# A change to a kernel

A Trainium2 kernel in raw Bass. Each change is traced through the code before it is run; then its result is given, and at the end why.

## The inputs

From the reference program:

~~~python
D_MODEL = 1024
BATCH = 1
SEQ = 256
DEPTH = 2
GRID_W = 64
CTX_LEN = 256
N_MIXERS = 2
N_ATTN_LAYERS = (DEPTH + 1) // 2
N_POOL_LAYERS = DEPTH // 2
N_MOD = 6
N_HEADS = 8
HEAD_DIM = 64
V_DIM = 2 * HEAD_DIM
ROPE_THETA = 10000.0
Q_BLOCK = 128
POOL_WINDOWS = (2, 4, 8, 16)
N_POOL_GROUPS = 4
POOL_GROUP_DIM = D_MODEL // N_POOL_GROUPS
N_EXPERTS = 32
N_EXPERT_GROUPS = 4
EXPERTS_PER_GROUP = N_EXPERTS // N_EXPERT_GROUPS
TOP_K = 2
D_EXPERT = D_MODEL // 2
MOE_BLOCK = 256
NORM_EPS = 1e-6
kernel_name = 'hybrid_diffattn_pool_moe_dit'
_drawn_inputs = setup_inputs
def setup_inputs(seed: int = 0) -> dict:
    key = jax.random.key(seed)
    ks = jax.random.split(key, 26)
    f32 = jnp.float32
    D = D_MODEL
    G = POOL_GROUP_DIM
    def nrm(k, shape, scale):
        return jax.random.normal(k, shape, f32) * scale
    return {
        'x': nrm(ks[0], (BATCH, SEQ, D), 1.0),
        'c': nrm(ks[1], (BATCH, D), 1.0),
        'ctx': nrm(ks[2], (BATCH, CTX_LEN, D), 1.0),
        'c_ctx': nrm(ks[3], (D,), 1.0),
        'ada_w': nrm(ks[4], (DEPTH, D, N_MOD * D), 0.5 * D ** -0.5),
        'ada_b': nrm(ks[5], (DEPTH, N_MOD * D), 0.01),
        'norm1_g': 1.0 + nrm(ks[6], (DEPTH, D), 0.05),
        'norm2_g': 1.0 + nrm(ks[7], (DEPTH, D), 0.05),
        'attn_w_in': nrm(ks[8], (N_ATTN_LAYERS, D, 3 * D), D ** -0.5),
        'attn_w_out': nrm(ks[9], (N_ATTN_LAYERS, N_HEADS * V_DIM, D), (N_HEADS * V_DIM) ** -0.5),
        'attn_q_gain': 1.0 + nrm(ks[10], (N_ATTN_LAYERS, HEAD_DIM), 0.05),
        'attn_k_gain': 1.0 + nrm(ks[11], (N_ATTN_LAYERS, HEAD_DIM), 0.05),
        'attn_lq1': nrm(ks[12], (N_ATTN_LAYERS, HEAD_DIM), 0.1),
        'attn_lk1': nrm(ks[13], (N_ATTN_LAYERS, HEAD_DIM), 0.1),
        'attn_lq2': nrm(ks[14], (N_ATTN_LAYERS, HEAD_DIM), 0.1),
        'attn_lk2': nrm(ks[15], (N_ATTN_LAYERS, HEAD_DIM), 0.1),
        'attn_sub_gain': 1.0 + nrm(ks[16], (N_ATTN_LAYERS, V_DIM), 0.05),
        'pool_w_in': nrm(ks[17], (N_POOL_LAYERS, D, D), D ** -0.5),
        'pool_w_group': nrm(ks[18], (N_POOL_LAYERS, N_POOL_GROUPS, G, G), G ** -0.5),
        'pool_scale': 1.0 + nrm(ks[19], (N_POOL_LAYERS, D), 0.1),
        'pool_w_out': nrm(ks[20], (N_POOL_LAYERS, D, D), D ** -0.5),
        'router_w': nrm(ks[21], (D, N_EXPERTS), D ** -0.5),
        'router_b': nrm(ks[22], (N_EXPERTS,), 0.01),
        'moe_w_gate': nrm(ks[23], (DEPTH, N_EXPERTS, D, D_EXPERT), D ** -0.5),
        'moe_w_up': nrm(ks[24], (DEPTH, N_EXPERTS, D, D_EXPERT), D ** -0.5),
        'moe_w_down': nrm(ks[25], (DEPTH, N_EXPERTS, D_EXPERT, D), D_EXPERT ** -0.5),
    }
def setup_inputs(seed=0):
    import zlib
    import numpy as np
    out = dict(_drawn_inputs(seed))
    spreads = {}
    factors = {'attn_q_gain': 5.665, 'attn_lq2': 8.0, 'router_b': 3.139}
    for name, (base, spread) in spreads.items():
        noise = np.random.default_rng([zlib.crc32(name.encode()), seed]).standard_normal(out[name].shape)
        drawn = base * np.exp(spread * noise) if base else spread * noise
        out[name] = jnp.asarray(drawn.astype(out[name].dtype))
    for name, factor in factors.items():
        out[name] = (out[name] * factor).astype(out[name].dtype)
    return out
~~~

## The kernel

This version passes the check below. Parts that the changes do not touch are left out, as marked.

~~~python
import math
from contextlib import ExitStack
import numpy as np
import concourse.bass as bass
from concourse import mybir
F32 = mybir.dt.float32
BF16 = mybir.dt.bfloat16
I32 = mybir.dt.int32
ALU = mybir.AluOpType
ACT = mybir.ActivationFunctionType
AX = mybir.AxisListType.X
P = 128
D = 1024
KC = D // P
SEQ = 256
NT = SEQ // P
HEADS, HD = 8, 64
EPS = 1e-6
LAM_INIT = 0.8 - 0.6 * math.exp(-0.3 * 0)
SCALE = HD ** -0.5
NE, NG, PER_G = 32, 4, 8
FF = 512
SLOTS = 64
OVER = (2 * SEQ) // (SLOTS + 1)
GRP = 3
BODY = 2 * GRP
TURNS = NE // BODY
GW = GRP * SLOTS
WINDOWS = (2, 4, 8, 16)
PAD = max(WINDOWS) // 2
UP = SEQ + 2 * PAD
C_ID, C_TRI, C_ONES, C_SEL = 0, 128, 256, 384
C_IOTA = 512
C_STACK = C_IOTA + GW
C_W4 = C_STACK + 32
C_W32 = C_W4 + 4
C_BASE = C_W32 + 32
C_DELTA = C_BASE + 32
C_TILE = C_DELTA + 32
N_CONST = C_TILE + 8
V_C, V_N1, V_N2, V_PS, V_SUB, V_ADA = 0, 16, 32, 48, 56, 57
N_VEC = V_ADA + 64
R_QG, R_KG, R_LQ, R_RB = 0, 64, 128, 384
N_ROW = 416
OUT_SCALE = 1 - LAM_INIT
PE_BLOCKS = (0, 1, 8, 9, 10, 11)
ADA_AT = {0: 8, 2: 9, 6: 10, 8: 11}
UNIT_LOADS = ((0, 2, 9, 11), (1, 3, 8, 10), ("k", 4, 5, 6, 7))
COL_PARTS = (0, 1, 3, 4)
# ... lines 50 to 74 left out
def program(nc, x_d, ctx_d, ada_w, ada_b, w_in, w_out, pool_in, pool_grp, pool_out, router_w,
            w_gate, w_up, w_down, vec_d, row_d, const_d, rope_d, inv_n_d, out_d):
    stack = ExitStack()
    with stack:
        def sb(name, n, dt=F32):
            return stack.enter_context(nc.sbuf_tensor(name, [P, n], dt))
        def sem(name):
            return stack.enter_context(nc.semaphore(name))
        ring = sb("ring", 36864)
        X = sb("X", 2048)
        HT = sb("HT", 4096)
        KT = sb("KT", 4096)
        QT = sb("QT", 2048)
        TMP = sb("TMP", 2048)
# ... lines 89 to 96 left out
        PS = stack.enter_context(nc.psum_tensor("PS", [P, 8, 512], F32))
        def bank(i, n=1):
            return PS[:, i, :] if n == 1 else PS[:, i:i + n, :].rearrange("p b n -> p (b n)")
        ident = const[:, C_ID:C_ID + P]
        tri = const[:, C_TRI:C_TRI + P]
# ... lines 102 to 104 left out
        def unit(i):
            return ring[:, 8192 * i:8192 * (i + 1)].rearrange("p (k n) -> p k n", k=8)
        vals = ring[:, 24576:28672].rearrange("p (t n) -> p t n", t=4)
        work = 28672
        modraw = ring[:, work:work + 1024]
# ... lines 110 to 120 left out
        wmix = ring[:, work + 3072:work + 4096].rearrange("p (b n) -> p b n", b=2)
        wT = ring[:, work + 4096:work + 5120].rearrange("p (b c n) -> p b c n", b=2, c=4)
        o_sb = ring[:, work + 5120:work + 6144].rearrange("p (b n) -> p b n", b=8)
        ctx_sb = TMP[:, :].rearrange("p (t d) -> p t d", t=NT)
        hT = HT[:, :].rearrange("p (k t) -> p k t", k=KC)
        oT = HT[:, 0:2048].rearrange("p (h t) -> p h t", h=HEADS)
        h2T = HT[:, 0:2048].rearrange("p (k t) -> p k t", k=KC)
        gate_row = [TMP[:, 0:1024], TMP[:, 1024:2048], HT[:, 2048:3072], HT[:, 3072:4096]]
        kT = KT[:, :].rearrange("p (h t) -> p h t", h=HEADS)
        qT = [z.rearrange("p (h t) -> p h t", h=HEADS) for z in (QT[:, :], ring[:, work + 6144:work + 8192])]
        xn = KT[:, 0:2048].rearrange("p (t d) -> p t d", t=NT)
        slot = [ring[:, 12288 * i:12288 * (i + 1)] for i in range(3)]
# ... lines 133 to 150 left out
        def rt(i, n=64):
            return TMP[:, 64 * i:64 * i + n]
        def t2(ap):
            return ap.rearrange("p (t e) -> p t e", t=NT)
# ... lines 155 to 168 left out
        def ust(b, i, n=1):
            return stat[:, 50 + 10 * b + i:50 + 10 * b + i + n]
        def inv_z(u, m, n=1):
            return stat[:, 2 * (u % 4) + m:2 * (u % 4) + m + n]
        oss, oms = stat[:, 18:34], stat[:, 34:50]
        def col(l, what):
            c = 32 * l + 8 * what
            return cols[:, c:c + 8]
        def bias_col(i):
            l, p = divmod(i, 6)
            c = V_ADA + 8 * (4 * l + COL_PARTS.index(p))
            return vec[:, c:c + 8]
# ... lines 181 to 189 left out
        proj_done, proj_used, sq_ready, qn_ready, kq_tr, kq_in = (sem(n) for n in ("proj_done", "proj_used", "sq_ready", "qn_ready", "kq_tr", "kq_in"))
        scored, max_ready, exp_done, w_ready, w_tr, wT_ready, pv_done, o_ready, on_ready, o_tr, oT_ready = (
            sem(n) for n in ("scored", "max_ready", "exp_done", "w_ready", "w_tr", "wT_ready", "pv_done", "o_ready", "on_ready", "o_tr", "oT_ready"))
        op_done, x_upd, ssn_ready, xn_ready, nt_tr, h2_v, h2_a = (sem(n) for n in ("op_done", "x_upd", "ssn_ready", "xn_ready", "nt_tr", "h2_v", "h2_a"))
        rt_part, rt_sb, rt_logit, lg_ready, lg_exp, rt_sel, rt_cnt, routed = (sem(n) for n in ("rt_part", "rt_sb", "rt_logit", "lg_ready", "lg_exp", "rt_sel", "rt_cnt", "routed"))
# ... lines 195 to 199 left out
            def __init__(self, l):
                self.l = l
                self.gu_in = [sem(f"gu_in{l}_{i}") for i in range(3)]
                self.dn_in = [sem(f"dn_in{l}_{i}") for i in range(3)]
                (self.shifted, self.parts, self.sg_done, self.s_ready, self.xg_done, self.xs_done, self.gu_done,
                 self.silu_done, self.h_ready, self.tr_done, self.t_ready, self.dn_done, self.y_v, self.y_a, self.acc_done) = (
                    sem(f"{n}{l}") for n in ("shifted", "parts", "sg_done", "s_ready", "xg_done", "xs_done", "gu_done",
                                             "silu_done", "h_ready", "tr_done", "t_ready", "dn_done", "y_v", "y_a", "acc_done"))
                (self.ov_in, self.ov_shift, self.ov_parts, self.ov_sg, self.ov_s, self.ov_xg, self.ov_xs, self.ov_gu,
                 self.ov_silu, self.ov_h, self.ov_tr, self.ov_t, self.ov_yv, self.ov_ya) = (
                    sem(f"ov_{n}{l}") for n in ("in", "shift", "parts", "sg", "s", "xg", "xs", "gu", "silu", "h", "tr", "t", "yv", "ya"))
            def slot(self, e):
                return (e + self.l) % 3
# ... lines 213 to 216 left out
        def _(sp):
            def rows_of(w, c0, n):
                return w.rearrange("(k p) n -> p k n", p=P)[:, :, c0:c0 + n]
            def load_expert(L, e, s, freed=False):
                if freed:
                    sp.wait_ge(L.gu_done, e - 2)
                if isinstance(e, int) and e == NE - 1:
                    for part in range(2):
                        for a, w in enumerate((w_gate, w_up)):
                            sp.dma_start(gu_w[s][:, 4 * part:4 * part + 4, a, :],
                                         w[L.l, e, 512 * part:512 * part + 512].rearrange("(k p) f -> p k f", p=P)
                                         ).then_inc((L.gu_in[s], last_in)[part], 16)
                else:
                    sp.dma_start(gu_w[s][:, :, 0, :], w_gate[L.l, e].rearrange("(k p) f -> p k f", p=P)).then_inc(L.gu_in[s], 16)
                    sp.dma_start(gu_w[s][:, :, 1, :], w_up[L.l, e].rearrange("(k p) f -> p k f", p=P)).then_inc(L.gu_in[s], 16)
# ... lines 232 to 237 left out
            def load_ada(i, u):
                for half in range(2):
                    sp.dma_start(unit(u)[:, :, 512 * half:512 * half + 512],
                                 rows_of(ada_w[i // 6], D * (i % 6) + 512 * half, 512)).then_inc(unit_in[u][half], 16)
            def load_rows(i, part, u):
                w = ada_w[i // 6, 512 * part:512 * part + 512, D * (i % 6):D * (i % 6) + D]
                sp.dma_start(unit(u)[:, 4 * part:4 * part + 4, :], w.rearrange("(k p) n -> p k n", p=P)).then_inc(unit_in[u][part], 16)
# ... lines 245 to 257 left out
            for i in range(4, 8):
                for part in range(2):
                    if i == 4:
                        sp.wait_ge(proj_done, 4)
                    else:
                        sp.wait_ge(ada_acc, 2 * (i - 3) + part + 1)
                    load_rows(i, part, 2)
# ... lines 265 to 275 left out
            L = layers[0]
# ... lines 277 to 323 left out
            def inverse_root(n, ap):
                pool.wait_ge(ms_ready, n + 1)
                nc.gpsimd.tensor_tensor(ap, ap, mhalf[:, 0:ap.shape[1]], ALU.pow).then_inc(pow_done, 1)
# ... lines 327 to 335 left out
        def _(pe):
            mm, tr = nc.tensor.matmul, nc.tensor.transpose
            def ada_mm(i, u):
                if i == 0:
                    pe.wait_ge(silu_c, 1)
                else:
                    pe.wait_ge(mod_used, i)
                for half in range(2):
                    pe.wait_ge(unit_in[u][half], 16 * UNIT_LOADS[u].index(i) + 16)
                    for c in range(2):
                        for j in range(4):
                            k = 2 * j + c
                            ins = mm(PS[32 * j:32 * j + 32, half, :], ccols[:, 32 * k:32 * k + 32],
                                     unit(u)[:, k, 512 * half:512 * half + 512], start=c == 0, stop=c == 1)
                    ins.then_inc(mod_mm, 1)
            def ada_fin(i):
                if i in PE_BLOCKS:
                    n = PE_BLOCKS.index(i)
                    for half in range(2):
                        pe.wait_ge(mod_raw, 2 * n + half + 1)
                        if i % 6 in COL_PARTS:
                            for k in range(4 * half, 4 * half + 4):
                                ins = tr(PS[:, half, 128 * (k % 4):128 * (k % 4) + 128], modraw[:, P * k:P * k + P], ident)
                        else:
                            ins = mm(bank(half), sel, modraw[:, 512 * half:512 * half + 512], start=True, stop=True)
                else:
                    pe.wait_ge(ada_acc, 2 * (i - 1))
                    pe.wait_ge(mod_used, i)
                    acc = acc_of.get(i, modraw)
                    if i % 6 in COL_PARTS:
                        for k in range(KC):
                            ins = mm(PS[:, 0, k:k + 1], acc[:, P * k:P * k + P], ones[:, 0:1], start=True, stop=True)
                    else:
                        for half in range(2):
                            ins = mm(bank(half), ones, acc[:, 512 * half:512 * half + 512], start=True, stop=True)
                ins.then_inc(mod_fin, 1)
            pe.wait_ge(const_in, 16)
# ... lines 373 to 379 left out
                    ins = tr(PS[:, 4 + k % 2, P * t:P * t + P], xn0[:, t, P * k:P * k + P], ident)
                ins.then_inc(xt_x, 1)
                for t in range(NT):
                    ins = tr(PS[:, 6 + k % 2, P * t:P * t + P], ctx_sb[:, t, P * k:P * k + P], ident)
                ins.then_inc(xt_c, 1)
            for i in range(2):
                ada_mm(i, i)
                ada_fin(i)
            fin_at = {(1, 0): 2, (2, 1): 3, (5, 0): 4, (7, 0): 5, (8, 0): 6, (9, 0): 7}
            def proj(n):
                which, t, u = ("k", n, 2) if n < 4 else ("q", n - 4, 1) if n < 6 else ("v", n - 6, 0)
                if which != "k":
                    pe.wait_ge(w_in_s[which], 16)
                if n >= 2:
                    pe.wait_ge(proj_used, n - 1)
                for half in range(2):
                    if which == "k":
                        pe.wait_ge(unit_in[2][half], 16)
                    for k in range(KC):
                        if n == 0 and half == 0:
                            pe.wait_ge(h_x, KC + k + 1)
                        elif n == 2 and half == 0:
                            pe.wait_ge(h_c, KC + k + 1)
                        ins = mm(bank(4 + 2 * (n % 2) + half), hT[:, k, P * t:P * t + P],
                                 unit(u)[:, k, 512 * half:512 * half + 512], start=k == 0, stop=k == KC - 1)
                    if half == 1:
                        ins.then_inc(proj_done, 1)
                    if (n, half) in fin_at:
                        ada_fin(fin_at[n, half])
            def kq_transpose(m):
                pe.wait_ge(qn_ready, m + 1)
                if m >= 1:
                    pe.wait_ge(kq_in, m)
                for h in range(HEADS):
                    ins = tr(PS[:, 2 + h // 4, P * (h % 4):P * (h % 4) + P], qn[:, P * h:P * h + P], ident)
                ins.then_inc(kq_tr, 1)
            def scores(u):
                qt, h = divmod(u, HEADS)
                if u >= 2:
                    pe.wait_ge(exp_done, u - 1)
                else:
                    pe.wait_ge(proj_used, 9 + u)
                for m in range(2):
                    ins = mm(bank(4 + 2 * (u % 2) + m), qT[m][:, h, P * qt:P * qt + P], kT[:, h, :], start=True, stop=True)
                ins.then_inc(scored, 1)
            def turn_outputs(g):
                pe.wait_ge(on_ready, g + 1)
                if g >= 2:
                    pe.wait_ge(mod_used, 12)
                for j in range(4):
                    ins = tr(PS[:, (2, 2, 0, 1)[g], P * j:P * j + P], o_sb[:, 4 * (g % 2) + j, :], ident)
                ins.then_inc(o_tr, 1)
            for n in range(10):
                if n == 9:
                    pe.wait_ge(kq_in, 6)
                    scores(0)
                proj(n)
                if 1 <= n <= 6:
                    kq_transpose(n - 1)
            scores(1)
            def project_outputs(q):
                for h in range(HEADS):
                    ins = mm(bank(4 + q), oT[:, h, P * (q // 2):P * (q // 2) + P],
                             unit(2)[:, h, 512 * (q % 2):512 * (q % 2) + 512], start=h == 0, stop=h == HEADS - 1)
                ins.then_inc(op_done, 1)
            for u in range(16):
                if u == 15:
                    pe.wait_ge(w_in_s["o"], 16)
                    pe.wait_ge(exp_done, 15)
                    pe.wait_ge(oT_ready, 2)
                    project_outputs(0)
                pe.wait_ge(w_ready, u + 1)
                if u >= 1:
                    pe.wait_ge(wT_ready, u)
                if u in (7, 11):
                    pe.wait_ge(oT_ready, u // 4)
                for c in range(4):
                    ins = tr(PS[:, 2, P * c:P * c + P], wmix[:, u % 2, P * c:P * c + P], ident)
                ins.then_inc(w_tr, 1)
                if u < 14:
                    scores(u + 2)
                pe.wait_ge(wT_ready, u + 1)
                if u >= 1:
                    pe.wait_ge(o_ready, 2 * u)
                h = u % HEADS
                for c in range(4):
                    ins = mm(PS[:, 3, 0:128], wT[:, u % 2, c, :], vals[:, c, P * h:P * h + P], start=c == 0, stop=c == 3)
                ins.then_inc(pv_done, 1)
                if u in (6, 10, 14):
                    turn_outputs((u - 6) // 4)
                if u in ADA_AT:
                    ada_mm(ADA_AT[u], (1, 0, 1, 0)[ADA_AT[u] - 8])
                if u - 1 in ADA_AT:
                    ada_fin(ADA_AT[u - 1])
            for q in range(1, 4):
                if q == 2:
                    pe.wait_ge(exp_done, 16)
                    pe.wait_ge(oT_ready, 4)
                project_outputs(q)
                if q == 1:
                    turn_outputs(3)
            def norm_transpose(n):
                pe.wait_ge(xn_ready, 2 * n + 2)
                for k in range(KC):
                    if k >= 4:
                        pe.wait_ge((h2_v, h2_a)[k % 2], 4 * n + (k - 4) // 2 + 1)
                    for t in range(NT):
                        ins = tr(PS[:, 4 + k % 4, P * t:P * t + P], xn[:, t, P * k:P * k + P], ident)
                    ins.then_inc(nt_tr, 1)
                pe.wait_ge(h2_v, 4 * n + 4)
                pe.wait_ge(h2_a, 4 * n + 4)
            def route_products(L):
                pe.wait_ge(rw_in, 16)
                for c in range(2):
                    for j in range(4):
                        ins = mm(PS[32 * j:32 * j + 32, 0, 0:256], rw[:, 2 * j + c, :], h2T[:, 2 * j + c, :],
                                 start=c == 0, stop=c == 1)
                ins.then_inc(rt_part, 1)
                pe.wait_ge(rt_sb, L.l + 1)
                for t in range(NT):
                    ins = mm(PS[:, 1, 32 * t:32 * t + 32], part_lg[:, P * t:P * t + P],
                             const[:, C_STACK:C_STACK + 32], start=True, stop=True)
                ins.then_inc(rt_logit, 1)
                pe.wait_ge(rt_sel, L.l + 1)
                chosen = t2(rt(8))
                mm(PS[:, 2, 0:32], tri, chosen[:, 0, :], start=True, stop=True)
                mm(PS[:, 2, 32:64], ones, chosen[:, 0, :], start=True, stop=False)
                mm(PS[:, 2, 32:64], tri, chosen[:, 1, :], start=False, stop=True)
                mm(PS[:, 2, 64:96], ones, chosen[:, 0, :], start=True, stop=False)
                mm(PS[:, 2, 64:96], ones, chosen[:, 1, :], start=False, stop=True).then_inc(rt_cnt, 1)
            def accumulate_zero(start):
                z = ccols[:, :].bitcast(BF16)
                for b in range(4):
                    ins = mm(bank(b), z[:, 0:128], z[:, :], start=start, stop=not start, skip_group_check=True)
                return ins
            def gather(k0, n, dst):
                for c in range(2):
                    for t in range(NT):
                        ins = mm(PS[:, dst, GW * c:GW * c + n], xn[:, t, P * (k0 + c):P * (k0 + c) + P], s01[:, t, 0:n],
                                 start=t == 0, stop=t == NT - 1)
                return ins
            def gate_up(s, xs, j, ks):
                for k in ks:
                    for f in range(2):
                        ins = mm(PS[64 * f:64 * f + 64, 4, :], xs[:, k, SLOTS * j:SLOTS * j + SLOTS],
                                 gu_w[s][:, k, :, 256 * f:256 * f + 256], start=k == 0, stop=k == KC - 1)
                return ins
            def transposes(first):
                if first is not None:
                    for t in range(NT):
                        tr(PS[:, 5, P * t:P * t + P], sg[:, t, first:first + P], ident)
                for c in range(2):
                    ins = tr(PS[:, 5, 256 + P * c:256 + P * c + P], h_sb[:, P * c:P * c + P], ident)
                return ins
            def down(s):
                for c in range(4):
                    a, b = divmod(c, 2)
                    lhs = t_sb[:, 256 + P * b + 64 * a:256 + P * b + 64 * a + 64]
                    for f in range(2):
                        ins = mm(PS[64 * f:64 * f + 64, 6, :], lhs, dn_w[s][:, c, 512 * f:512 * f + 512],
                                 start=c == 0, stop=c == 3)
                return ins
            def combine():
                for t in range(NT):
                    for f in range(2):
                        mm(bank(2 * t + f), t_sb[:, P * t:P * t + P], y_sb[:, 512 * f:512 * f + 512], start=False, stop=False,
                           skip_group_check=True)
            def experts(L):
# ... lines 548 to 557 left out
                def step(e, c, it, last=False):
                    j, n = c % GRP, c + 1
                    pe.wait_ge(L.h_ready, e + 1)
                    transposes(None if c % 2 else SLOTS * c).then_inc(L.tr_done, 1)
                    if not last:
                        pe.wait_ge(L.gu_in[L.slot(n)], (2 * it + n // 3) * 32 + 32)
# ... lines 564 to 620 left out
            for b in range(8):
                if b >= 4:
                    pe.wait_ge(up_ready, b - 3)
                for k in range(KC):
                    ins = mm(PS[:, 4 + b % 4, 0:256], pool_w[:, k, P * b:P * b + P], h2T[:, k, :],
                             start=k == 0, stop=k == KC - 1)
                ins.then_inc(u_done, 1)
            for q in range(8):
                g, ob = divmod(q, 2)
                pe.wait_ge(d_ready, g + 1)
                if q < 4:
                    pe.wait_ge(up_ready, q + 5)
                else:
                    pe.wait_ge(y1_ready, q - 3)
                for i in range(2):
                    ins = mm(PS[:, 4 + q % 4, 0:256], grp_w[:, g, i, P * ob:P * ob + P], dT[:, 2 * g + i, :],
                             start=i == 0, stop=i == 1)
                ins.then_inc(y1_done, 1)
            pe.wait_ge(y1_ready, 8)
            pe.wait_ge(pout_in, 16)
            for q in range(4):
                for k in range(KC):
                    ins = mm(bank(q), y1T[:, k, P * (q // 2):P * (q // 2) + P],
                             pout_w[:, k, 512 * (q % 2):512 * (q % 2) + 512], start=k == 0, stop=k == KC - 1)
                ins.then_inc(po_done, 1)
# ... lines 646 to 649 left out
        def _(act):
            A = nc.scalar.activation
# ... lines 652 to 664 left out
            for t in range(NT):
                act.wait_ge(ss_ready, 2 + t)
                A(sq, x_sb[:, t, :], ACT.Square, accum_out=ss0[:, 2 + t:3 + t]).then_inc(ss_ready, 1)
            def mod_copy(i):
                n = PE_BLOCKS.index(i)
                if i >= 1:
                    act.wait_ge(mod_fin, i)
                for half in range(2):
                    act.wait_ge(mod_mm, 2 * n + half + 1)
                    nc.scalar.copy(modraw[:, 512 * half:512 * half + 512], bank(half)).then_inc(mod_raw, 1)
            for k in range(KC):
                act.wait_ge(xt_c, k + 1)
                nc.scalar.copy(hT[:, k, 256:512], PS[:, 6 + k % 2, 0:256]).then_inc(h_c, 1)
            mod_copy(0)
            mod_copy(1)
            act.wait_ge(mod_used, 2)
            act.wait_ge(h_c, KC)
            for k in range(KC):
                A(hT[:, k, 256:512], hT[:, k, 256:512], ACT.Identity, bias=col(2, 1)[:, k:k + 1],
                  scale=col(2, 0)[:, k:k + 1]).then_inc(h_c, 1)
            act.wait_ge(lam_sum, 1)
            A(lam_s, lam_s, ACT.Exp).then_inc(lam_exp, 1)
            for g, p in ((0, 2), (1, 5)):
                act.dma_start(gate_row[g], ada_b[0, D * p:D * (p + 1)].partition_broadcast(P)).then_inc(bias0_in, 16)
            def kq_copy(m):
                act.wait_ge(kq_tr, m + 1)
                src = bank(2, 2).rearrange("p (h t) -> p h t", h=HEADS)
                if m < 4:
                    ins = nc.scalar.copy(kT[:, :, P * m:P * m + P], src)
                else:
                    act.wait_ge(q_zeroed, 2)
                    for a in range(2):
                        r = slice(64 * a, 64 * a + 64)
                        ins = nc.scalar.copy(qT[a][r, :, P * (m - 4):P * (m - 4) + P], src[r])
                ins.then_inc(kq_in, 1)
            def exponentials(u):
                b = u % 2
                act.wait_ge(max_ready, u + 1)
                if u >= 2:
                    act.wait_ge(w_ready, u - 1)
                for m in range(2):
                    ins = A(probs[:, b, m, :], bank(4 + 2 * b + m), ACT.Exp, bias=ust(b, 2 + m),
                            scale=SCALE, accum_out=ust(b, 4 + m))
                ins.then_inc(exp_done, 1)
            def outputs(g):
                act.wait_ge(o_tr, g + 1)
                A(oT[:, 4 * (g % 2):4 * (g % 2) + 4, P * (g // 2):P * (g // 2) + P],
                  bank((2, 2, 0, 1)[g]).rearrange("p (j n) -> p j n", j=4), ACT.Identity,
                  scale=vec[:, V_SUB:V_SUB + 1]).then_inc(oT_ready, 1)
            for n in range(10):
                if n == 9:
                    exponentials(0)
                act.wait_ge(proj_done, n + 1)
                src = bank(4 + 2 * (n % 2), 2)
                if n >= 6:
                    nc.scalar.copy(vals[:, n - 6, :], src).then_inc(proj_used, 1)
                else:
                    if n >= 1:
                        act.wait_ge(qn_ready, n)
                    nc.scalar.copy(raw, src).then_inc(proj_used, 1)
                    act.wait_ge(proj_used, n + 1)
                    nc.scalar.square(sq, raw).then_inc(sq_ready, 1)
                if 1 <= n <= 6:
                    kq_copy(n - 1)
            for g, p in ((2, 2), (3, 5)):
                act.dma_start(gate_row[g], ada_b[1, D * p:D * (p + 1)].partition_broadcast(P)).then_inc(bias1_in, 16)
            exponentials(1)
            for u in range(16):
                act.wait_ge(w_tr, u + 1)
                if u >= 2:
                    act.wait_ge(pv_done, u - 1)
                nc.scalar.copy(wT[:, u % 2].rearrange("p c n -> p (c n)"), bank(2)).then_inc(wT_ready, 1)
                if u - 1 in ADA_AT:
                    mod_copy(ADA_AT[u - 1])
                act.wait_ge(pv_done, u + 1)
                if u >= 8 and u % 4 == 0:
                    act.wait_ge(o_tr, u // 4 - 1)
                A(o_sb[:, u % 8, :], PS[:, 3, 0:128], ACT.Identity, scale=inv_z(u, 0)).then_inc(o_ready, 1)
                if u >= 1:
                    act.wait_ge(o_ready, 2 * u)
                A(PS[:, 3, 128:256], PS[:, 3, 0:128], ACT.Square, scale=inv_z(u, 0),
                  accum_out=oss[:, u:u + 1]).then_inc(o_ready, 1)
                if u < 14:
                    exponentials(u + 2)
                if u in (6, 10, 14):
                    outputs((u - 6) // 4)
            outputs(3)
            act.wait_ge(scored, 16)
            act.dma_start(rw, router_w.rearrange("(k p) e -> p k e", p=P)).then_inc(rw_in, 16)
            act.wait_ge(oT_ready, 4)
            act.wait_ge(mod_used, 12)
            def norm_part(n, l, what):
                for t in range(NT):
                    act.wait_ge(x_upd, 4 * n + 2 * t + 2)
                    if n or t:
                        act.wait_ge(ssn_ready, 2 * n + t)
                    A(bank(0, 2), x_sb[:, t, :], ACT.Square, accum_out=ssn[:, t:t + 1]).then_inc(ssn_ready, 1)
                for k in range(1, KC, 2):
                    act.wait_ge(nt_tr, 8 * n + k + 1)
                    A(h2T[:, k, :], PS[:, 4 + k % 4, 0:256], ACT.Identity, bias=col(l, what + 1)[:, k:k + 1],
                      scale=col(l, what)[:, k:k + 1]).then_inc(h2_a, 1)
            def route_part(L):
                act.wait_ge(rt_part, L.l + 1)
                nc.scalar.copy(part_lg, PS[:, 0, 0:256]).then_inc(rt_sb, 1)
                act.wait_ge(lg_ready, L.l + 1)
                A(rt(0), rt(0), ACT.Exp).then_inc(lg_exp, 1)
            def spread(L, xs, k0, n, src):
                for c in range(2):
                    k = k0 + c
                    ins = A(xs[:, k, 0:n], PS[:, src, GW * c:GW * c + n], ACT.Identity,
                            bias=col(L.l, 3)[:, k:k + 1], scale=col(L.l, 2)[:, k:k + 1])
                return ins
            def upper_outputs(second):
                return nc.scalar.copy(y_sb[64 * second:64 * second + 64, 512:1024], PS[64:128, 6, :])
            def experts(L):
                for r in range(4):
                    act.wait_ge(L.xg_done, r + 1)
                    spread(L, xsT[0], 2 * r, GW, 7 - r % 2).then_inc(L.xs_done, 1)
                act.wait_ge(L.gu_done, 1)
                A(silu_sb, PS[:, 4, 0:256], ACT.Silu).then_inc(L.silu_done, 1)
                def step(e, c, it, last=False):
                    j = c % GRP
                    act.wait_ge(L.tr_done, e + 1)
                    a = 256 * (c % 2)
                    nc.scalar.copy(t_sb[:, a:512], PS[:, 5, a:512]).then_inc(L.t_ready, 1)
                    act.wait_ge(L.dn_done, e + 1)
                    upper_outputs(c % 2).then_inc(L.y_a, 1)
                    more = not isinstance(it, int) and j < 2
                    if more:
                        act.wait_ge(L.xg_done, (2 * it + c // 3) * 4 + 5 + 2 * j)
                        spread(L, xsT[(c // 3 + 1) % 2], 4 * j, GW, 7).then_inc(L.xs_done, 1)
                    if not last:
                        act.wait_ge(L.gu_done, e + 2)
                        act.wait_ge(L.h_ready, e + 1)
                        A(silu_sb, PS[:, 4, 0:256], ACT.Silu).then_inc(L.silu_done, 1)
                    if more:
# ... lines 801 to 809 left out
                with act.If(n_ov > 0):
                    with act.Fori(0, OVER) as i:
                        with act.If(i < n_ov):
# ... lines 813 to 817 left out
                            act.wait_ge(L.ov_tr, i + 1)
                            nc.scalar.copy(t_sb, bank(5)).then_inc(L.ov_t, 1)
                            act.wait_ge(L.dn_done, NE + i + 1)
                            upper_outputs(0).then_inc(L.ov_ya, 1)
# ... lines 822 to 825 left out
            for b in range(8):
                act.wait_ge(u_done, b + 1)
                if b < 2:
                    act.wait_ge(borders, 1)
                else:
                    act.wait_ge(d_ready, b // 2)
                nc.scalar.copy(up[:, b % 2, PAD:PAD + SEQ], PS[:, 4 + b % 4, 0:256]).then_inc(up_ready, 1)
            for q in range(8):
                act.wait_ge(y1_done, q + 1)
# ... lines 835 to 843 left out
        def _(dve):
            V = nc.vector
            linked = [0]
            def link(ins):
                linked[0] += 1
                ins.then_inc(chain, 1)
                dve.wait_ge(chain, linked[0])
# ... lines 851 to 874 left out
            def mod_use(i):
                l, p = divmod(i, 6)
                dve.wait_ge(mod_fin, i + 1)
                if i:
                    dve.wait_ge(mod_used, i)
                if p not in COL_PARTS:
                    dve.wait_ge((bias0_in, bias1_in)[l], 32)
                    g = gate_row[2 * l + (p == 5)]
                    V.tensor_tensor(g, bank(0, 2), g, ALU.add).then_inc(mod_used, 1)
                    return
                parts = bank(0, 2).rearrange("p (k j m) -> p k j m", k=KC, j=4)
                who = 2 if i < 2 else 1
                if i in PE_BLOCKS:
                    for m in range(who):
                        ins = V.reduce_sum(nt_tmp[:, 8 * m:8 * m + 8], parts[:, :, :, m], AX)
                    link(ins)
                q = COL_PARTS.index(p)
                for m in range(who):
                    to = col(2 if m else l, (1, 0, 3, 2)[q])
                    s = nt_tmp[:, 8 * m:8 * m + 8] if i in PE_BLOCKS else PS[:, 0, 0:8]
                    if q % 2 == 0:
                        ins = V.tensor_tensor(to, s, bias_col(i), ALU.add)
                    else:
                        ins = V.tensor_tensor(nt_tmp[:, 16 + 8 * m:24 + 8 * m], s, bias_col(i), ALU.add)
                if q % 2:
                    link(ins)
                    v0 = (V_N1 if q == 1 else V_N2) + 8 * l
                    for m in range(who):
                        to = col(2 if m else l, (1, 0, 3, 2)[q])
                        ins = V.scalar_tensor_tensor(to, nt_tmp[:, 16 + 8 * m:24 + 8 * m], 1.0, vec[:, v0:v0 + 8], ALU.add, ALU.mult)
                ins.then_inc(mod_used, 1)
            def accumulate(i, u):
# ... lines 907 to 909 left out
                elif i >= 3:
                    dve.wait_ge(mod_fin, i if acc_of.get(i - 1, modraw) is acc else i - 1)
                for k in range(KC):
                    if k % 4 == 0:
                        dve.wait_ge(unit_in[u][k // 4], 16 * UNIT_LOADS[u].index(i) + 16)
                    if k == 0:
                        ins = V.tensor_scalar(acc, unit(u)[:, k, :], ccols[:, 0:1], None, ALU.mult)
                    else:
                        ins = V.scalar_tensor_tensor(acc, unit(u)[:, k, :], ccols[:, 32 * k:32 * k + 1], acc, ALU.mult, ALU.add)
                    if k % 4 == 3:
                        ins.then_inc(ada_acc, 1)
                        if k == 3:
                            dve.wait_ge(ada_acc, 2 * i - 3)
                    else:
                        link(ins)
            for k in range(KC):
# ... lines 926 to 937 left out
            def kq_item(m):
                t = m if m < 4 else m - 4
                turned = m >= 4 or m < 2
                dve.wait_ge(sq_ready, m + 1)
# ... lines 942 to 945 left out
                if turned:
                    a = 0 if m >= 4 else 2
                    r4 = raw.rearrange("p (h q s n) -> p h q s n", q=2, s=2, n=16)
                    b4 = rb.rearrange("p (h q s n) -> p h q s n", q=2, s=2, n=16)
# ... lines 950 to 956 left out
                    link(V.tensor_tensor(ra, ra, rb, ALU.add))
                else:
                    link(V.tensor_tensor(ra.rearrange("p (h d) -> p h d", d=HD), raw.rearrange("p (h d) -> p h d", d=HD),
                                         rows[:, R_KG:R_KG + HD].unsqueeze(1).broadcast_to([P, 16, HD]), ALU.mult))
# ... lines 961 to 966 left out
            kq_item(0)
            accumulate(3, 1)
            kq_item(1)
            mod_use(2)
            kq_item(2)
            mod_use(3)
            kq_item(3)
            dve.wait_ge(qn_ready, 4)
            V.memset(qT[0][64:128, :, :], 0.0).then_inc(q_zeroed, 1)
            V.memset(qT[1][0:64, :, :], 0.0).then_inc(q_zeroed, 1)
            accumulate(4, 2)
            kq_item(4)
            kq_item(5)
            mod_use(4)
            for i in range(5, 8):
                accumulate(i, 2)
                if i >= 6:
                    mod_use(i - 1)
            def maxima(u):
                b = u % 2
                dve.wait_ge(scored, u + 1)
                if u >= 2:
                    dve.wait_ge(w_ready, u - 1)
                link(V.reduce_max(ust(b, 0, 2), PS[:, 4 + 2 * b:6 + 2 * b, :], AX))
                V.tensor_scalar(ust(b, 2, 2), ust(b, 0, 2), -SCALE, None, ALU.mult).then_inc(max_ready, 1)
            def mix(u):
                b = u % 2
                dve.wait_ge(exp_done, u + 1)
                if u >= 4:
                    dve.wait_ge(o_ready, 2 * (u - 3))
                link(V.reciprocal(inv_z(u, 0, 2), ust(b, 4, 2)))
                link(V.tensor_scalar(ust(b, 8), inv_z(u, 1), ust(b, 4), neglam, ALU.mult, ALU.mult))
                if u >= 2:
                    dve.wait_ge(w_tr, u - 1)
                V.scalar_tensor_tensor(wmix[:, b, :], probs[:, b, 1, :], ust(b, 8), probs[:, b, 0, :],
                                       ALU.mult, ALU.add).then_inc(w_ready, 1)
            def squares(g):
                dve.wait_ge(o_ready, 8 * (g + 1))
                V.tensor_scalar(oms[:, 4 * g:4 * g + 4], oss[:, 4 * g:4 * g + 4], OUT_SCALE ** -2 / P, EPS * OUT_SCALE ** -2,
                                ALU.mult, ALU.add).then_inc(ms_ready, 1)
            def normalise(g):
                dve.wait_ge(pow_done, 8 + g + 1)
                o = o_sb[:, 4 * (g % 2):4 * (g % 2) + 4, :]
                V.tensor_tensor(o, o, oms[:, 4 * g:4 * g + 4].unsqueeze(2).broadcast_to([P, 4, P]), ALU.mult).then_inc(on_ready, 1)
            maxima(0)
            mix(0)
            mod_use(7)
            maxima(1)
            for u in range(16):
                if u < 15:
                    mix(u + 1)
                if u in (4, 8, 12):
                    squares(u // 4 - 1)
                if u < 14:
                    maxima(u + 2)
                if u in (4, 8, 12):
                    normalise(u // 4 - 1)
                if u - 1 in ADA_AT:
                    mod_use(ADA_AT[u - 1])
            squares(3)
            normalise(3)
            def residual(g, first, wait):
                for q in range(4):
                    wait(q)
                    if g or q:
                        dve.wait_ge(x_upd, 4 * g + q)
                    half = slice(512 * (q % 2), 512 * (q % 2) + 512)
                    link(V.tensor_tensor(res_t, bank(first + q), gate_row[g][:, half], ALU.mult))
                    xs = x_sb[:, q // 2, half]
                    V.tensor_tensor(xs, xs, res_t, ALU.add).then_inc(x_upd, 1)
            def norm_part(n, l, what):
                for t in range(NT):
                    dve.wait_ge(ssn_ready, 2 * n + t + 1)
                    dve.wait_ge(x_upd, 4 * n + 2 * t + 2)
                    V.tensor_scalar(msn[:, t:t + 1], ssn[:, t:t + 1], 1.0 / D, EPS, ALU.mult, ALU.add).then_inc(ms_ready, 1)
                    dve.wait_ge(pow_done, 12 + 2 * n + t + 1)
                    V.tensor_scalar(xn[:, t, :], x_sb[:, t, :], msn[:, t:t + 1], None, ALU.mult).then_inc(xn_ready, 1)
                for k in range(0, KC, 2):
                    dve.wait_ge(nt_tr, 8 * n + k + 1)
                    V.tensor_scalar(h2T[:, k, :], PS[:, 4 + k % 4, 0:256], col(l, what)[:, k:k + 1],
                                    col(l, what + 1)[:, k:k + 1], ALU.mult, ALU.add).then_inc(h2_v, 1)
            def across(ap, n=NE):
                return ap.unsqueeze(2).broadcast_to([P, NT, n])
            def row(c, n, m=NT):
                return const[:, c:c + n].unsqueeze(1).broadcast_to([P, m, n])
            def routing(L):
                pr, pm, t, oh1, oh2, srt = (t2(rt(i)) for i in range(6))
                chosen, pd = t2(rt(8)), t2(rt(9))
                sm = rt(10, 64)
                mx, z, tm, v1, v2, v12 = (sm[:, 2 * i:2 * i + 2] for i in range(6))
                gs, gt = sm[:, 16:24].rearrange("p (t g) -> p t g", t=NT), sm[:, 24:32].rearrange("p (t g) -> p t g", t=NT)
                gsel, gm1 = sm[:, 32:40].rearrange("p (t g) -> p t g", t=NT), sm[:, 40:48].rearrange("p (t g) -> p t g", t=NT)
                ov, cum, before = rt(11, 32), rt(11, 64)[:, 32:64], rt(12, 32)
                late, tile_e, cnt = rt(12, 64)[:, 32:64], rt(7, 8), rt(6)[:, 0:32]
                dve.wait_ge(rt_logit, L.l + 1)
                lg = PS[:, 1, 0:64].rearrange("p (t e) -> p t e", t=NT)
                link(V.tensor_tensor(pr, lg, rbias[:, :].unsqueeze(1).broadcast_to([P, NT, NE]), ALU.add))
                link(V.reduce_max(mx, pr, AX))
                V.tensor_tensor(pr, pr, across(mx), ALU.subtract).then_inc(lg_ready, 1)
                dve.wait_ge(lg_exp, L.l + 1)
                link(V.reduce_sum(z, pr, AX))
                link(V.reciprocal(z, z))
                link(V.tensor_tensor(pr, pr, across(z), ALU.mult))
                for tt in range(NT):
                    for g in range(NG):
# ... lines 1072 to 1081 left out
                def g8(ap, tt):
                    return ap[:, tt].unsqueeze(2).broadcast_to([P, NG, PER_G])
                def e4(ap, tt):
                    return ap[:, tt].rearrange("p (g s) -> p g s", g=NG)
# ... lines 1086 to 1091 left out
                def first_largest(v, oh):
                    link(V.reduce_max(v, pm, AX))
                    link(V.tensor_tensor(t, pm, across(v), ALU.is_equal))
                    link(V.tensor_tensor(t, t, row(C_W32, NE), ALU.mult))
                    link(V.reduce_max(tm, t, AX))
                    link(V.tensor_tensor(oh, t, across(tm), ALU.is_equal))
# ... lines 1098 to 1123 left out
            def overflow_tiles(L):
                cum, tile_e = rt(11, 64)[:, 32:64], rt(7, 8)
                cmp = rt(0, 7 * 32).rearrange("p (i e) -> p i e", i=OVER)
                link(V.tensor_tensor(cmp, cum.unsqueeze(1).broadcast_to([P, OVER, NE]),
                                     const[:, C_TILE:C_TILE + OVER].unsqueeze(2).broadcast_to([P, OVER, NE]), ALU.is_le))
                link(V.reduce_sum(tile_e[:, 0:OVER], cmp, AX))
                link(V.tensor_copy(tile_e[:, OVER:OVER + 1], cum[:, NE - 1:NE]))
                V.tensor_copy(ov_info[:, :], tile_e[:, 0:8]).then_inc(routed, 1)
                dve.wait_ge(routed, L.l + 1)
# ... lines 1133 to 1145 left out
            def lower_outputs(second):
                return V.tensor_copy(y_sb[64 * second:64 * second + 64, 0:512], PS[0:64, 6, :])
# ... lines 1148 to 1150 left out
                def hidden(n):
                    dve.wait_ge(L.silu_done, n)
                    V.tensor_tensor(h_sb, silu_sb, PS[:, 4, 256:512], ALU.mult).then_inc(L.h_ready, 1)
                hidden(1)
                def step(e, c, it, last=False):
                    if not isinstance(it, int) and c % GRP == 0:
                        g = 2 * it + c // 3 + 1
                        V.tensor_scalar(pcur, pcur, -float(GW), None, ALU.add).then_inc(L.shifted, 1)
                        dve.wait_ge(L.shifted, g)
                        b = (c // 3 + 1) % 2 * GW
                        choose(GW, sg[:, :, b:b + GW], (L.parts, g + 1), (L.sg_done, g + 1), L.s_ready, (L.s_ready, g))
                    dve.wait_ge(L.dn_done, e + 1)
                    lower_outputs(c % 2).then_inc(L.y_v, 1)
                    if not last:
                        hidden(e + 2)
# ... lines 1166 to 1192 left out
            for g, w in enumerate(WINDOWS):
                dve.wait_ge(up_ready, 2 * g + 2)
                cur, reach, a = up, 1, 0
                while reach < w:
                    nxt = pool_sum[a]
                    back, fore = (1, 0) if reach == 1 else (reach // 2, reach // 2)
                    lo, hi = reach, UP - reach + 1
                    link(V.tensor_tensor(nxt[:, :, lo:hi], cur[:, :, lo - back:hi - back], cur[:, :, lo + fore:hi + fore], ALU.add))
# ... lines 1201 to 1209 left out
_DIRECT = ["x", "ctx", "ada_w", "ada_b", "attn_w_in", "attn_w_out", "pool_w_in", "pool_w_group", "pool_w_out",
           "router_w", "moe_w_gate", "moe_w_up", "moe_w_down"]
def kernel(**inputs):
# ... lines 1213 to 1215 left out
    def columns(v):
        return v.reshape(-1, KC, P).transpose(2, 0, 1).reshape(P, -1)
# ... lines 1218 to 1226 left out
    args = [nc.dram_tensor(f"in_{n}", v.shape, mybir.dt.from_np(v.dtype), kind="ExternalInput").ap() for n, v in arrays.items()]
    out = nc.dram_tensor("out", (1, SEQ, D), F32, kind="ExternalOutput").ap()
# ... lines 1229 to 1232 left out
~~~

## The check

Each version is built for the chip and then run in the instruction-level simulator with its race detector on. The run must end, and the outputs must be finite and agree with the reference within bounds. A version can fail by a data race, a semaphore race, a deadlock, NaN or inf, wrong values, a read of memory that it has not written, or a refusal by the build. The simulator fills memory that was never written with NaN and refuses most reads of bytes that still belong to an earlier tile.

## Change 1, to the kernel above

~~~diff
--- before.py
+++ after.py
@@ -437,6 +437,14 @@
                 if 1 <= n <= 6:
                     kq_transpose(n - 1)
             scores(1)
+            def values_product(u):
+                pe.wait_ge(wT_ready, u + 1)
+                if u >= 1:
+                    pe.wait_ge(o_ready, 2 * u)
+                h = u % HEADS
+                for c in range(4):
+                    ins = mm(PS[:, 3, 0:128], wT[:, u % 2, c, :], vals[:, c, P * h:P * h + P], start=c == 0, stop=c == 3)
+                ins.then_inc(pv_done, 1)
             def project_outputs(q):
                 for h in range(HEADS):
                     ins = mm(bank(4 + q), oT[:, h, P * (q // 2):P * (q // 2) + P],
@@ -448,6 +456,8 @@
                     pe.wait_ge(exp_done, 15)
                     pe.wait_ge(oT_ready, 2)
                     project_outputs(0)
+                if u < 14:
+                    scores(u + 2)
                 pe.wait_ge(w_ready, u + 1)
                 if u >= 1:
                     pe.wait_ge(wT_ready, u)
@@ -456,21 +466,15 @@
                 for c in range(4):
                     ins = tr(PS[:, 2, P * c:P * c + P], wmix[:, u % 2, P * c:P * c + P], ident)
                 ins.then_inc(w_tr, 1)
-                if u < 14:
-                    scores(u + 2)
-                pe.wait_ge(wT_ready, u + 1)
                 if u >= 1:
-                    pe.wait_ge(o_ready, 2 * u)
-                h = u % HEADS
-                for c in range(4):
-                    ins = mm(PS[:, 3, 0:128], wT[:, u % 2, c, :], vals[:, c, P * h:P * h + P], start=c == 0, stop=c == 3)
-                ins.then_inc(pv_done, 1)
+                    values_product(u - 1)
                 if u in (6, 10, 14):
                     turn_outputs((u - 6) // 4)
                 if u in ADA_AT:
                     ada_mm(ADA_AT[u], (1, 0, 1, 0)[ADA_AT[u] - 8])
                 if u - 1 in ADA_AT:
                     ada_fin(ADA_AT[u - 1])
+            values_product(15)
             for q in range(1, 4):
                 if q == 2:
                     pe.wait_ge(exp_done, 16)
@@ -729,13 +733,7 @@
             for g, p in ((2, 2), (3, 5)):
                 act.dma_start(gate_row[g], ada_b[1, D * p:D * (p + 1)].partition_broadcast(P)).then_inc(bias1_in, 16)
             exponentials(1)
-            for u in range(16):
-                act.wait_ge(w_tr, u + 1)
-                if u >= 2:
-                    act.wait_ge(pv_done, u - 1)
-                nc.scalar.copy(wT[:, u % 2].rearrange("p c n -> p (c n)"), bank(2)).then_inc(wT_ready, 1)
-                if u - 1 in ADA_AT:
-                    mod_copy(ADA_AT[u - 1])
+            def output_copy(u):
                 act.wait_ge(pv_done, u + 1)
                 if u >= 8 and u % 4 == 0:
                     act.wait_ge(o_tr, u // 4 - 1)
@@ -744,10 +742,20 @@
                     act.wait_ge(o_ready, 2 * u)
                 A(PS[:, 3, 128:256], PS[:, 3, 0:128], ACT.Square, scale=inv_z(u, 0),
                   accum_out=oss[:, u:u + 1]).then_inc(o_ready, 1)
+            for u in range(16):
+                act.wait_ge(w_tr, u + 1)
+                if u >= 2:
+                    act.wait_ge(pv_done, u - 1)
+                nc.scalar.copy(wT[:, u % 2].rearrange("p c n -> p (c n)"), bank(2)).then_inc(wT_ready, 1)
+                if u - 1 in ADA_AT:
+                    mod_copy(ADA_AT[u - 1])
                 if u < 14:
                     exponentials(u + 2)
+                if u >= 1:
+                    output_copy(u - 1)
                 if u in (6, 10, 14):
                     outputs((u - 6) // 4)
+            output_copy(15)
             outputs(3)
             act.wait_ge(scored, 16)
             act.dma_start(rw, router_w.rearrange("(k p) e -> p k e", p=P)).then_inc(rw_in, 16)
@@ -1013,13 +1021,13 @@
             mod_use(7)
             maxima(1)
             for u in range(16):
-                if u < 15:
-                    mix(u + 1)
-                if u in (4, 8, 12):
+                if u in (5, 9, 13):
                     squares(u // 4 - 1)
                 if u < 14:
                     maxima(u + 2)
-                if u in (4, 8, 12):
+                if u < 15:
+                    mix(u + 1)
+                if u in (5, 9, 13):
                     normalise(u // 4 - 1)
                 if u - 1 in ADA_AT:
                     mod_use(ADA_AT[u - 1])
~~~

### Trace

1. Hunks in order.
 - PE: the PV product becomes `values_product(u)` (wT, `vals`, bank 3; waits `wT_ready`, `o_ready`; raises `pv_done`).
 - PE loop: `scores(u + 2)` (banks 4-7) moves ahead of the `w_ready` wait. `values_product(u - 1)` replaces the product of `u`, so `pe.wait_ge(wT_ready, u + 1)` leaves turn `u`. `values_product(15)` follows the loop.
 - ACT: the o_sb and Square work becomes `output_copy`, run as `output_copy(u - 1)` after `exponentials(u + 2)`; `output_copy(15)` follows the loop.
 - DVE: `maxima(u + 2)` goes before `mix(u + 1)`; `squares`/`normalise` move to turns 5, 9, 13.

2. First trips: can the new order stall?
 - PE turn 0: `scores(2)` waits `exp_done` 1, met by `exponentials(0)` in the projection loop. `w_ready` 1 comes from `mix(0)`; then `w_tr` 1.
 - DVE turn 0: `maxima(2)` needs `scored` 3 and `w_ready` 1, both available. `mix(1)` needs `exp_done` 2, from `exponentials(1)`.
 - ACT turn 0: `copy` on `w_tr` 1, then `exponentials(2)` on `max_ready` 3 and `w_ready` 1.
 - PE turn 1: `scores(3)` on `exp_done` 2, `w_ready` 2, `wT_ready` 1, then `values_product(0)` gives `pv_done` 1. ACT turn 1 does `exponentials(3)` (`max_ready` 4 from DVE turn 1) and `output_copy(0)`. No cycle.

3. Do the added ADA pieces stall? PE turn 0 runs `ada_mm(8, 1)` after `mod_used` 8 from `mod_use(7)`, placed before the DVE loop. ACT turn 1 runs `mod_copy(8)`, PE turn 1 `ada_fin(8)`, DVE turn 1 `mod_use(8)`; each needs only earlier work.

4. Are scores banks and wT reused safely? `scores(u + 2)` rewrites the banks of `u` after `exp_done` u+1, and `exponentials(u)` itself waited for `maxima(u)`. `copy(u)` rewrites wT[u%2] after `pv_done` u-1, which is `values_product(u - 2)`, its last reader. Both are ordered by those waits.

5. Is bank 3 safe? `values_product(u - 1)` waits `o_ready` 2(u-1), which covers `output_copy(u - 2)` including its Square. For u=6 that is `o_ready` 10, raised by `output_copy(4)` in ACT turn 5. inv_z: `mix(u + 1)` waits `o_ready` 2(u-2), so `output_copy(u - 3)` has read the slot that is overwritten. Ordered.

6. Does the delayed normalisation fit? `squares(0)` at DVE turn 5 needs `o_ready` 8, from `output_copy(3)` in ACT turn 4. That turn needs `max_ready` 7, from DVE turn 4. `normalise(0)` then raises `on_ready` 1 after `mix(6)`. It does not depend on anything ACT does in turn 6.

7. Bank 2 at PE turn 6. The transposes `tr(PS[:, 2, P * c:P * c + P], wmix[:, u % 2, ...], ident)` write bank 2 and raise `w_tr` 7. ACT turn 6 waits `w_tr` 7 and reads it: `nc.scalar.copy(wT[:, u % 2]..., bank(2)).then_inc(wT_ready, 1)`, giving `wT_ready` 7. PE next runs `values_product(5)`, waiting only `wT_ready` 6 and `o_ready` 10, both from ACT turn 5. Then `turn_outputs(0)` waits `on_ready` 1 and, with `(2, 2, 0, 1)[0]` = 2, transposes o_sb into bank 2.
 Does another wait put ACT's copy before that write? `g >= 2` is false, so no `mod_used` wait applies. `on_ready` 1 comes from DVE turn 5 after `mix(6)`, whose waits are `exp_done` 7, `o_ready` 6 and `w_tr` 5. None implies `wT_ready` 7. Previously the turn's own product waited `wT_ready` 7 before `turn_outputs(0)`; that wait has moved to PE turn 7. So a PE write and an ACT read of the same columns of bank 2 are unordered. The Trainium skill (PSUM page) says two engines on one bank and quadrant at once raise a collision and that colliding reads return wrong data.

8. Remaining places. Turn 10, g=1, repeats the hazard: `values_product(9)` waits `wT_ready` 10, while the copy gives 11. Turn 14, g=2, uses bank 0, and g=3 uses bank 1 after the loop, so neither overlaps bank 2. The `u in (7, 11)` wait on `oT_ready` protects only the next wmix transposes against `outputs`. At the tail, `values_product(15)` gives `pv_done` 16, `output_copy(15)` gives `o_ready` 32, then `squares(3)`, `normalise(3)` and `turn_outputs(3)` proceed without a cycle.

9. Weighing: no stall appears before turn 6, and the moved instructions keep their operand forms. The first fault to be expected is the unordered bank 2 access between `turn_outputs(0)` and the wT copy of unit 6, which the race detector should report. Damaged wT values could follow from the same fault, but later. The forecast is a data race.

Verdict before the run: it fails with a data race (chance of passing: 3 in 100).

### Result

The version failed with a data race.

~~~text
PsumBankConflict: PSUM bank conflict (core 0): Activation READ(PS) and the earlier PE WRITE(PS) both use PSUM bank 2, partitions 0-31, and nothing orders them: the earlier instruction is PE instruction #440 and engine Activation is only synchronized with PE instructions through #432.
Prior Instruction I-968 :  PE Matmult out=[dt.float32@PS_set+1408:[[4096, 128], [1, 128]]] in=[dt.float32@const_set:[[844, 128], [1, 128]], dt.float32@ring_set+34176:[[36864, 128], [1, 128]]] start_tensor_calc=True stop_tensor_calc=True is_transpose=True tile_size=(128, 128) tile_position=(0, 0)  update:S[o_tr]++1
Current Instruction I-2690 : ACT TensorCopy wait:S[pv_done]>=5 out=[dt.float32@ring_set+32768:[[36864, 128], [1, 512]]] in=[dt.float32@PS_set+1024:[[4096, 128], [1, 512]]]  update:S[wT_ready]++1
~~~

## Trying a fix

Step 7 found it: PE #440 is the last `turn_outputs(0)` transpose (offset 1408, bank 2), while ACT's unit 6 copy is synchronized only through #432, the `w_tr` 7 transpose. One repair is to supply `wT_ready` 7, and 11 for g=1, before those writes.

~~~diff
--- before.py
+++ after.py
@@ -425,4 +425,6 @@
             def turn_outputs(g):
                 pe.wait_ge(on_ready, g + 1)
+                if g < 2:
+                    pe.wait_ge(wT_ready, 4 * g + 7)
                 if g >= 2:
                     pe.wait_ge(mod_used, 12)
~~~

The waits put ACT's bank 2 copies of units 6 and 10 before the output transposes. No cycle arises: each copy needs `w_tr` 7 or 11 and `pv_done` 5 or 9, all raised earlier by PE. Turns 14 and the tail use banks 0 and 1. The delayed products stay behind the loop's other waits. The remaining risk is a left-out load whose semaphore formerly implied more finished work; that seems small. Chance of passing: 88 in 100.

The patched version passed the check.

The pass confirms that `wT_ready` 7 and 11 suffice in the simulator and that no stall or second fault was hidden; the patched version was not run on a chip. The patch supplies the missing order. `values_product(5)` and `values_product(9)` still precede the wait. What it holds back is `turn_outputs(0)` and `turn_outputs(1)`, and what PE issues after them, such as `ada_mm(10, 1)` in turn 6. Both places on bank 2 are mended; no other shows.

## Why change 1 failed

PE and ACT run independently, so PE may rewrite the part of a PSUM bank that ACT reads only behind a wait that implies the end of that read. A wait on DVE's work serves only if that work itself came after the read. The work behind `on_ready` 1 did not wait for ACT's copy of unit 6, so `turn_outputs(0)` could write bank 2 during or before that copy. Before the change the turn's own product did `pe.wait_ge(wT_ready, u + 1)` ahead of `turn_outputs`.

A chip can be affected too: the transposes can replace unit 6's weights before they are copied, besides the collision that step 7 names (not run).

The trace in hindsight. The forecast was right, and step 7 decided it. Recounted: `exp_done` 7, `o_ready` 6 and `w_tr` 5 for `mix(6)`, `o_ready` 10 for `values_product(5)`, and `o_ready` 32 at the tail all hold. Step 8's second place, turn 10, is the same fault; the patched version closes it with the same added wait, and the failing run's message does not report it. The result settles that no stall comes before turn 6, and the pass of the patched version supports steps 2 to 6 in the simulator. Step 3 passes over the `unit_in` waits of `ada_mm`, some of whose loads are in left-out lines.

To carry over. When a product is moved one turn later in a software pipeline, list each wait that leaves its old place. Then check every access between there and the point where the same count is next waited for, if it touches memory whose earlier use the wait covered and no other wait orders it. Here the departed `wT_ready` wait also guarded `turn_outputs`, which shares bank 2 with the `wmix` transposes.
